# A change to a kernel

A Trainium2 kernel in Tile for eight cores. Each change is traced through the code before it is run; then its result is given, and at the end why.

## The inputs

From the reference program:

~~~python
D_MODEL = 2048
BATCH = 1
SEQ = 512
DEPTH = 1
CHUNK = 64
MEM_LEN = 256
H_A = 16
HKV_A = 2
G_A = H_A // HKV_A
HD_A = 64
WINDOW = 128
W_CH = WINDOW // CHUNK
H_B = 16
HD_B = 64
QBLK = 128
H_C = 4
HD_C = 256
NUM_BUCKETS = 32
MAX_DISTANCE = 128
A_Q = H_A * HD_A
A_KV = HKV_A * HD_A
B_W = H_B * HD_B
C_W = H_C * HD_C
N_BRANCH = 3
BRANCH_W = 1024
LN_EPS = 1e-5
SPLIT_SIZES = (A_Q, A_KV, A_KV, A_Q,
               B_W, B_W, B_W, H_B, B_W,
               C_W, C_W,
               N_BRANCH * D_MODEL)
N_IN = sum(SPLIT_SIZES)
kernel_name = "hybrid_swa_sink_fox_memxattn_deepnorm"
_drawn_inputs = setup_float32
def setup_float32(seed: int = 0) -> dict:
    key = jax.random.key(0)
    ks = jax.random.split(key, 16)
    beta = (8.0 * DEPTH) ** -0.25
    f32 = jnp.float32
    x = jax.random.normal(ks[0], (BATCH, SEQ, D_MODEL), f32)
    mem = jax.random.normal(ks[1], (BATCH, MEM_LEN, D_MODEL), f32)
    ln_in_g = 1.0 + 0.02 * jax.random.normal(ks[2], (D_MODEL,), f32)
    ln_in_b = 0.02 * jax.random.normal(ks[3], (D_MODEL,), f32)
    rel_table = 0.5 * jax.random.normal(ks[4], (NUM_BUCKETS, H_A), f32)
    col_scale = jnp.concatenate([
        jnp.ones((A_Q + A_KV,), f32), jnp.full((A_KV,), beta, f32), jnp.ones((A_Q + 2 * B_W,), f32),
        jnp.full((B_W,), beta, f32), jnp.ones((H_B + B_W + 2 * C_W + N_BRANCH * D_MODEL,), f32)])
    w_in = jax.random.normal(ks[5], (DEPTH, D_MODEL, N_IN), f32) * (D_MODEL ** -0.5) * col_scale
    b_gate = 0.02 * jax.random.normal(ks[6], (DEPTH, N_BRANCH, D_MODEL), f32)
    b_forget = jnp.linspace(1.0, 6.0, H_B, dtype=f32)[None, :] + 0.1 * jax.random.normal(ks[7], (DEPTH, H_B), f32)
    sinks = 0.5 * jax.random.normal(ks[8], (DEPTH, H_A), f32)
    mkv_scale = jnp.concatenate([jnp.ones((C_W,), f32), jnp.full((C_W,), beta, f32)])
    w_mem_kv = jax.random.normal(ks[9], (DEPTH, D_MODEL, 2 * C_W), f32) * (D_MODEL ** -0.5) * mkv_scale
    w_branch = jax.random.normal(ks[10], (DEPTH, N_BRANCH, BRANCH_W, D_MODEL), f32) * (BRANCH_W ** -0.5) * beta
    w_out = jax.random.normal(ks[11], (DEPTH, D_MODEL, D_MODEL), f32) * (D_MODEL ** -0.5) * beta
    ln_g = 1.0 + 0.02 * jax.random.normal(ks[12], (DEPTH, D_MODEL), f32)
    ln_b = 0.02 * jax.random.normal(ks[13], (DEPTH, D_MODEL), f32)
    return {"x": x, "mem": mem, "ln_in_g": ln_in_g, "ln_in_b": ln_in_b, "rel_table": rel_table,
            "w_in": w_in, "b_gate": b_gate, "b_forget": b_forget, "sinks": sinks,
            "w_mem_kv": w_mem_kv, "w_branch": w_branch, "w_out": w_out, "ln_g": ln_g, "ln_b": ln_b}
def setup_float32(seed=0):
    import zlib
    import numpy as np
    out = dict(_drawn_inputs(seed))
    spreads = {}
    factors = {'mem': 8.0,
     'ln_in_g': 2.772,
     'ln_in_b': 2.939,
     'rel_table': 8.0,
     'b_gate': 8.0,
     'b_forget': 147.072,
     'sinks': 200.0,
     'w_mem_kv': 8.0,
     'ln_g': 24.551,
     'ln_b': 23.453}
    for name, (base, spread) in spreads.items():
        noise = np.random.default_rng([zlib.crc32(name.encode()), seed]).standard_normal(out[name].shape)
        drawn = base * np.exp(spread * noise) if base else spread * noise
        out[name] = __import__('jax').numpy.asarray(drawn.astype(out[name].dtype))
    for name, factor in factors.items():
        out[name] = (out[name] * factor).astype(out[name].dtype)
    return out
def setup_inputs():
    return {k: jnp.asarray(v).astype(jnp.bfloat16) for k, v in setup_float32(0).items()}
~~~

## The kernel

This version passes the check below. Parts that the changes do not touch are left out, as marked.

~~~python
import numpy as np
from concourse import mybir
import concourse.bass as bass
BF = mybir.dt.bfloat16
F16 = mybir.dt.float16
F32 = mybir.dt.float32
ACT = mybir.ActivationFunctionType
ALU = mybir.AluOpType
AX = mybir.AxisListType
GROUPS = [list(range(8))]
AQ, AK, AV, AG = 0, 1024, 1152, 1280
BQ, BK, BV, BFO, BG = 2304, 3328, 4352, 5376, 5392
# ... lines 13 to 20 left out
def _consts():
# ... lines 22 to 28 left out
    s2 = np.where(q % 2 == 0, 1.0, -1.0).astype(np.float32)[:, None]
    selg = [
        ((p[:, None] // 64 == 0) & (p[:, None] % 64 == 32 * g + p[None, :] % 32)).astype(np.float32)
        for g in (0, 1)
    ]
    cmask = np.where(p[None, :] > p[:, None], NEG, 0.0).astype(np.float32)
    tri = (p[:, None] <= np.arange(512)[None, :]).astype(np.float32)
    oneh = np.zeros((128, 192), np.float32)
    for d, b in enumerate(_BUCKETS):
        oneh[b, d] = 1.0
    epsr = np.zeros((128, 8), np.float32)
    epsr[:, 1] = EPS
# ... lines 41 to 46 stand in the diff
    def __getattr__(self, name):
        f = getattr(self._eng, name)
        def call(*a, **k):
            r = f(*a, **k)
            if r is not None and hasattr(r, "ins"):
                self._tc.keep_in_program_order(r)
            return r
        return call
def kernel(tc, ins, outs):
    nc = tc.nc
    assert len(_BUCKETS) == 191
    out = outs[0]
    w = ins["w_in"][0].rearrange("(k p) c -> p k c", p=128)
    wm = ins["w_mem_kv"][0].rearrange("(k p) c -> p k c", p=128)
    wb = ins["w_branch"][0].rearrange("n (k p) c -> p n k c", p=128)
    wo = ins["w_out"][0].rearrange("(k p) c -> p k c", p=128)
    x = ins["x"][0]
    mem = ins["mem"][0]
    early_d = nc.inline_tensor(_consts()[0], name="early")
    late_d = nc.inline_tensor(_consts()[1], name="late")
    relv_d = nc.dram_tensor("relv", (2, 128, 192), F32)
    pe, ve, ac, po, sp = (_InOrder(tc, e) for e in (nc.tensor, nc.vector, nc.scalar, nc.gpsimd, nc.sync))
    import contextlib
    with contextlib.ExitStack() as es:
        cp = es.enter_context(tc.sbuf_pool(name="const", bufs=1))
        ep = es.enter_context(tc.sbuf_pool(name="ev", bufs=4))
        m2 = es.enter_context(tc.sbuf_pool(name="m2", bufs=12))
        m1 = es.enter_context(tc.sbuf_pool(name="m1", bufs=20))
        wp = es.enter_context(tc.sbuf_pool(name="wts", bufs=20))
        pacc = es.enter_context(tc.psum_pool(name="pacc", bufs=4))
        psc = es.enter_context(tc.psum_pool(name="psc", bufs=2))
        ptr = es.enter_context(tc.psum_pool(name="ptr", bufs=2))
        def acc(cols=512):
            return pacc.tile([128, cols], F32, tag="acc", name="acc")
        def big(shape, dt, name):
            return m2.tile(shape, dt, tag="t", name=name)
        def mid(shape, dt, name):
            return m1.tile(shape, dt, tag="t", name=name)
        def small(shape, name, dt=F32):
            return cp.tile(shape, dt, name=name)
        xt = big([128, 1024], BF, "xt")
        xsrc = x[:, :].rearrange("t (h c) -> h t c", h=2)
        for h in range(2):
# ... lines 90 to 108 stand in the diff
            return lambda k: t[:, k, :]
        def wload256(src, off, name):
            ts = []
            for i in range(2):
                t = wp.tile([128, 8, 256], BF, tag="w", name=f"{name}{i}")
                sp.dma_start(out=t[:], in_=src[:, 8 * i:8 * i + 8, bass.ds(off, 256)])
# ... lines 115 to 136 stand in the diff
            pe.matmul(ps[:, 0:2], sels[0], mv[:], start=True, stop=True, skip_group_check=True)
            for i in range(1, ns):
                pe.matmul(ps[:, 1 + i:2 + i], sels[i], mv[:, 0:1], start=True, stop=True, skip_group_check=True)
            mr = small([128, 1 + ns], name + "mr")
            ve.tensor_tensor(out=mr[:], in0=ps[:], in1=epsr[:, 0:1 + ns], op=ALU.add)
            ve.tensor_tensor(out=mr[:, 2:], in0=mr[:, 2:], in1=mr[:, 2:], op=ALU.mult)
            va = small([128, 1], name + "va")
            ve.tensor_reduce(out=va[:], in_=mr[:, 1:], op=ALU.add, axis=AX.X)
# ... lines 145 to 212 stand in the diff
            for q in range(4):
                sp.dma_start(out=t[32 * q:32 * q + 32, :], in_=src[q * 512:(q + 1) * 512].unsqueeze(0).to_broadcast([32, 512]))
            rows[nm] = t
        def evac(dst, scale=None):
            def f(ps):
                if scale is None:
                    ac.copy(dst, ps[:])
# ... lines 220 to 257 stand in the diff
        zf = zt[:].rearrange("p t h -> p (t h)")
        ve.tensor_scalar(out=zmin[:], in0=zf, scalar1=-1.0, scalar2=None, op0=ALU.mult)
        ve.tensor_tensor(out=zmin[:], in0=zmin[:], in1=zf, op=ALU.min)
        for t in range(4):
            th = mid([128, 256], F32, "th")
            ac.activation(th[:], pst[t][:, 0:256], ACT.Tanh, scale=0.5)
            ve.scalar_tensor_tensor(out=gate_ab[:, t, :], in0=th[:], scalar=1.0, in1=pst[t][:, 0:256], op0=ALU.add, op1=ALU.mult)
            ve.tensor_copy(bv[:, t, :], pst[t][:, 256:384])
        ez = small([128, 8], "ez")
        ac.activation(ez[:], zmin[:], ACT.Exp)
        lz = small([128, 8], "lz")
        ac.activation(lz[:], ez[:], ACT.Ln, bias=1.0)
        nl = small([128, 8], "nl")
        ve.tensor_scalar(out=nl[:], in0=zf, scalar1=0.0, scalar2=-1.0, op0=ALU.min, op1=ALU.mult)
        ve.tensor_tensor(out=nl[:], in0=nl[:], in1=lz[:], op=ALU.add)
        nlh = small([128, 8], "nlh", F16)
        ve.tensor_copy(nlh[:], nl[:])
        nll = small([128, 8], "nll", F16)
        ve.tensor_tensor(out=nll[:], in0=nl[:], in1=nlh[:], op=ALU.subtract)
        cmask = cp.tile([128, 128], BF, name="cmask")
        po.tensor_copy(cmask[:], late[:, 0:128])
        tri = cp.tile([128, 512], F16, name="tri")
        po.tensor_copy(tri[:], late[:, 128:640])
        rel_bc = small([32, 2], "rel_bc")
        po.tensor_copy(rel_bc[:], relt[:])
# ... lines 283 to 319 stand in the diff
            def f(ps):
                th = mid([128, 256], F32, "thc")
                ac.activation(th[:], ps[:], ACT.Tanh, scale=0.5)
                ve.scalar_tensor_tensor(out=gate_c[:, t, :], in0=th[:], scalar=1.0, in1=ps[:], op0=ALU.add, op1=ALU.mult)
            return f
        def mg_done(i):
            return lambda ps: ac.activation(thg[:, i, :], ps[:], ACT.Tanh, scale=0.5, bias=bgate[:, i:i + 1])
        wmg = {}
        def mg_gen(i):
            n, dt = i // 2, i % 2
            yield from ctype(lambda k: wmg[n](k, slice(dt * 128, dt * 128 + 128)), mg_done(i))
# ... lines 331 to 344 stand in the diff
        def fill(n):
            while n > 0:
                if cur[0] is None:
                    if not work:
                        return
                    cur[1], make = work.pop(0)
                    cur[0] = make()
                try:
                    n -= next(cur[0])
                except StopIteration:
                    cur[0] = None
        def need(name):
            while (cur[0] is not None and cur[1] == name) or any(w_[0] == name for w_ in work):
                fill(0.5)
        fill(4)
        adds = []
        for h in range(2):
            ps = psc.tile([128, 512], F32, tag="s", name="cumps")
            for s in range(4):
                for i, part in enumerate((nlh, nll)):
                    c = 2 * s + h
                    pe.matmul(ps[:, s * 128:512], part[:, c:c + 1].to_broadcast([128, 128]), tri[:, 0:512 - s * 128],
                              start=(s == 0 and i == 0), stop=(s == 3 and i == 1), skip_group_check=True)
            a = big([128, 512], F32, f"adds{h}")
            ac.copy(a[:], ps[:])
# ... lines 370 to 375 stand in the diff
            rv = mid([128, 192], F32, "relv")
            ac.copy(rv[:], ps[:])
            sp.dma_start(out=relv_d[h], in_=rv[:])
        bias0 = []
        for h in range(2):
            flat = relv_d[h].rearrange("p c -> (p c)")
            sk = flat[63:63 + 64 * 191].rearrange("(i c) -> i c", c=191)[:, 0:128]
            b0 = cp.tile([128, 128], F32, name=f"bias0{h}")
            sp.dma_start(out=b0[0:64, :], in_=sk)
            sp.dma_start(out=b0[64:128, :], in_=sk)
            bias0.append(b0)
        for n in (1, 0):
            wmg[n] = wload256(w, pid * 256 + (MG + n * 2048), f"wmg{n}")
        load_row("lig", ins["ln_in_g"])
        load_row("lib", ins["ln_in_b"])
        xqs = []
        for g in range(2):
            xq = mid([128, 512], BF, f"xq{g}")
            for q in range(4):
                sp.dma_start(out=xq[32 * q:32 * q + 32, :], in_=x[32 * g:32 * g + 32, q * 512:(q + 1) * 512])
            xqs.append(xq)
        wmg[2] = wload256(w, pid * 256 + (MG + 2 * 2048), "wmg2")
        load_row("lg", ins["ln_g"][0])
        load_row("lb", ins["ln_b"][0])
        wbr = []
        for n in (1, 0, 2):
            t = wp.tile([128, 8, 256], BF, tag="w", name=f"wbr{n}")
            sp.dma_start(out=t[:], in_=wb[:, n, :, bass.ds(pid * 256, 256)])
            wbr.append(t)
        wbr = [wbr[1], wbr[0], wbr[2]]
        wout = []
        for k in range(16):
            t = wp.tile([128, 2048], BF, tag="w", name=f"wout{k}")
            sp.dma_start(out=t[:], in_=wo[:, k, :])
            wout.append(t)
        nmax = small([128, 4, 2], "nmax")
        rsum = small([128, 4, 2], "rsum")
        rec = small([128, 4, 2], "rec")
        PB = []
        for qt in range(4):
            n = (qt + 1) * 128
            for h in range(2):
                hs_ = slice(h * 64, h * 64 + 64)
                ps = psc.tile([128, 512], F32, tag="s", name="sB")
                pe.matmul(ps[:, 0:n], bqT[hs_, qt * 128:(qt + 1) * 128], bkT[hs_, 0:n], start=True, stop=False, skip_group_check=True)
                pe.matmul(ps[:, n - 128:n], identb[:], cmask[:], start=False, stop=True, skip_group_check=True)
                sm = big([128, 512], F32, f"sm{h}")
                ve.tensor_tensor_reduce(out=sm[:, 0:n], in0=ps[:, 0:n], in1=adds[h][:, 0:n], scale=-1.0, scalar=1e38,
                                        op0=ALU.add, op1=ALU.min, accum_out=nmax[:, qt, h:h + 1])
# ... lines 425 to 431 left out
        def b_transpose(qt):
            nb = qt + 1
            pt = ptr.tile([128, 2, nb, 128], BF, tag="t", name="ptB")
            for h in range(2):
                for kt in range(nb):
                    pe.transpose(pt[:, h, kt, :], PB[2 * qt + h][:, kt * 128:(kt + 1) * 128], identb[:])
            ptb = big([128, 2, nb, 128], BF, f"ptb{qt}")
            if qt % 2 == 0:
                ve.tensor_copy(ptb[:], pt[:])
            else:
                ac.copy(ptb[:], pt[:])
            PTB[qt] = ptb
        def b_pv(qt):
            for h in range(2):
                for kt in range(qt + 1):
                    pe.matmul(oB[:, qt, h, :], PTB[qt][:, h, kt, :], bv[:, kt, h * 64:h * 64 + 64], start=kt == 0, stop=kt == qt, skip_group_check=True)
        b_transpose(0)
        b_transpose(1)
        fill(2)
        b_pv(0)
        b_transpose(2)
        fill(2)
        b_pv(1)
        b_transpose(3)
        fill(2)
        b_pv(2)
        fill(2)
        b_pv(3)
        ve.tensor_scalar(out=rsum[:], in0=rsum[:], scalar1=2.0, scalar2=None, op0=ALU.mult)
        ve.reciprocal(rec[:], rsum[:])
        tmpB = big([128, 8, 64], F32, "tmpB")
        gB = mid([128, 4, 128], BF, "gB")
        ve.tensor_tensor(out=tmpB[:], in0=oB[:].rearrange("p a b c -> p (a b) c"),
                         in1=rec[:].rearrange("p a b -> p (a b)").unsqueeze(2).to_broadcast([128, 8, 64]), op=ALU.mult)
        ve.tensor_tensor(out=gB[:], in0=tmpB[:].rearrange("p (a b) c -> p a (b c)", a=4), in1=gate_ab[:, :, 0:128], op=ALU.mult)
        fill(5)
        def gather(src_blocks, name):
            pt = ptr.tile([128, 4, 128], BF, tag="t", name=name + "pt")
            for i, b in enumerate(src_blocks):
                pe.transpose(pt[:, i, :], b, identb[:])
            mine = mid([128, 512], BF, name + "m")
            ve.tensor_copy(mine[:], pt[:].rearrange("p a b -> p (a b)"))
            every = ep.tile([128, 8, 512], BF, tag="e", name=name + "e")
            with tc.collective(replica_groups=GROUPS, shared_outs=[every[:]], sems=1) as cc:
                (recv,) = cc.sems
                inc = cc.remote_dma_broadcast_einops(every[:], mine[:], remote_sem=recv, repeat="R p f -> S p R f")
                cc.wait_inc(recv, inc, acquire=[every[:]])
# ... lines 479 to 485 stand in the diff
        sa = [big([128, 4, 128], F32, f"sa{h}") for h in range(2)]
        for h in range(2):
            hs_ = slice(h * 64, h * 64 + 64)
            ps = psc.tile([128, 4, 128], F32, tag="s", name="sA")
            for t in range(4):
                for e in range(2):
                    c = 2 * t + e
                    pe.matmul(ps[e * 64:e * 64 + 64, t, :], aqT[hs_, c * 64:c * 64 + 64], akT[hs_, c * 64:c * 64 + 128], start=True, stop=True, skip_group_check=True)
# ... lines 494 to 500 stand in the diff
        ve.tensor_tensor(out=sd[:], in0=snkb, in1=amx[:], op=ALU.subtract)
        ve.tensor_scalar(out=amx[:], in0=amx[:], scalar1=-1.0, scalar2=None, op0=ALU.mult)
        es_ = small([128, 2, 4], "es_")
        ac.activation(es_[:], sd[:], ACT.Exp)
        for h in range(2):
            for t in range(4):
                ac.activation(pa[:, h, t, :], sa[h][:, t, :], ACT.Exp, bias=amx[:, h, t:t + 1], accum_out=asum[:, h, t:t + 1])
        fill(20)
        pt = ptr.tile([128, 8, 128], BF, tag="t", name="ptA")
        for h in range(2):
            for t in range(4):
                pe.transpose(pt[:, h * 4 + t, :], pa[:, h, t, :], identb[:])
        pta = big([128, 8, 128], BF, "pta")
        ac.copy(pta[:], pt[:])
        fill(5)
        oA = psc.tile([128, 4, 2, 64], F32, tag="s", name="oA")
# ... lines 517 to 523 stand in the diff
        ve.reciprocal(arec[:].rearrange("p t h -> p h t"), asum[:])
        tmpA = big([128, 8, 64], F32, "tmpA")
        gA = mid([128, 4, 128], BF, "gA")
        ve.tensor_tensor(out=tmpA[:], in0=oA[:].rearrange("p a b c -> p (a b) c"),
                         in1=arec[:].rearrange("p a b -> p (a b)").unsqueeze(2).to_broadcast([128, 8, 64]), op=ALU.mult)
        ve.tensor_tensor(out=gA[:], in0=tmpA[:].rearrange("p (a b) c -> p a (b c)", a=4), in1=gate_ab[:, :, 128:256], op=ALU.mult)
# ... lines 530 to 535 stand in the diff
        pc = mid([128, 2, 256], BF, "pc")
# ... lines 537 to 543 stand in the diff
            ac.activation(pc[:, t, :], ps[:, t, :], ACT.Exp, bias=cmx[:, t:t + 1], accum_out=csum[:, t:t + 1])
        fill(8)
        pt = ptr.tile([128, 2, 2, 128], BF, tag="t", name="ptC")
        for t in range(2):
            for d in range(2):
                pe.transpose(pt[:, t, d, :], pc[:, t, d * 128:(d + 1) * 128], identb[:])
        ptc = mid([128, 2, 2, 128], BF, "ptc")
        ve.tensor_copy(ptc[:], pt[:])
        need("cg")
        fill(3)
        oC = psc.tile([128, 2, 256], F32, tag="s", name="oC")
        for t in range(2):
            for d in range(2):
                pe.matmul(oC[:, t, :], ptc[:, t, d, :], mv[:, d, :], start=d == 0, stop=d == 1, skip_group_check=True)
        crec = small([128, 2], "crec")
        ve.tensor_scalar(out=csum[:], in0=csum[:], scalar1=2.0, scalar2=None, op0=ALU.mult)
        ve.reciprocal(crec[:], csum[:])
        gC = mid([128, 2, 256], BF, "gC")
        for t in range(2):
            ve.scalar_tensor_tensor(out=gC[:, t, :], in0=oC[:, t, :], scalar=crec[:, t:t + 1], in1=gate_c[:, t, :], op0=ALU.mult, op1=ALU.mult)
        fill(6)
        eC = gather([gC[:, t, d * 128:(d + 1) * 128] for d in range(2) for t in range(2)], "eC")
        mrx = small([128, 2], "mrx")
        ve.tensor_copy(mrx[:, 0:1], xmean)
        ve.tensor_copy(mrx[:, 1:2], xr[:])
        hres = []
        for g in range(2):
            ps = psc.tile([128, 2], F32, tag="s", name="selps")
            pe.matmul(ps[:], selg[g], mrx[:], start=True, stop=True)
            mr = small([128, 2], f"mrg{g}")
            ve.tensor_copy(mr[:], ps[:])
            hr = big([128, 512], F32, f"hres{g}")
            ve.tensor_scalar(out=hr[:], in0=xqs[g][:], scalar1=mr[:, 0:1], scalar2=mr[:, 1:2], op0=ALU.subtract, op1=ALU.mult)
            ve.scalar_tensor_tensor(out=hr[:], in0=hr[:], scalar=ALPHA, in1=rows["lig"][:], op0=ALU.mult, op1=ALU.mult)
            ve.scalar_tensor_tensor(out=hr[:], in0=rows["lib"][:], scalar=ALPHA, in1=hr[:], op0=ALU.mult, op1=ALU.add)
            hres.append(hr)
        need("mg")
        mall = []
        for g in range(2):
            gs = slice(32 * g, 32 * g + 32)
            mine = mid([128, 8, 2, 32], BF, f"mm{g}")
            for dt in range(2):
                ds_ = slice(dt * 128, dt * 128 + 128)
                terms = []
                for n, e in ((1, eB), (0, eA), (2, eC)):
                    ps = acc(256)
# ... lines 590 to 595 left out
                        pe.matmul(ps[:], wbr[n][:, k, ds_], rhs, start=k == 0, stop=k == 7)
                    tm = mid([128, 8, 32], F32, f"term{n}")
                    ve.scalar_tensor_tensor(out=tm[:], in0=thg[:, 2 * n + dt, :].rearrange("p (a b) -> p a b", b=64)[:, :, gs], scalar=1.0,
                                            in1=ps[:].rearrange("p (a b) -> p a b", b=32), op0=ALU.add, op1=ALU.mult)
                    terms.append(tm)
                    if n == 0:
                        ve.tensor_tensor(out=terms[0][:], in0=terms[0][:], in1=terms[1][:], op=ALU.add)
                ve.tensor_tensor(out=mine[:, :, dt, :], in0=terms[0][:], in1=terms[2][:], op=ALU.add)
            ma = mid([128, 8, 64], BF, f"mall{g}")
            with tc.collective(replica_groups=GROUPS, shared_outs=[ma[:]], sems=1) as cc:
                (recv,) = cc.sems
# ... lines 607 to 622 stand in the diff
            ev = ep.tile([128, 8, 512], BF, tag="e", name=f"ev{g}")
            with tc.collective(replica_groups=GROUPS, shared_outs=[ev[:]], sems=1) as cc:
                (recv,) = cc.sems
                inc = cc.remote_dma_broadcast_einops(ev[:], yo[:], remote_sem=recv, repeat="R p f -> S p R f")
                cc.wait_inc(recv, inc, acquire=[ev[:]])
            ov = out[0].rearrange("(r a t) (q c) -> a q t r c", r=8, a=2, q=4)
            for q in range(4):
                sp.dma_start(out=ov[g, q], in_=ev[32 * q:32 * q + 32, :, :])
~~~

## The check

Each version is built for the chip and then run in the instruction-level simulator with its race detector on. The run must end, and the outputs must be finite and agree with the reference within bounds. A version can fail by a data race, a semaphore race, a deadlock, NaN or inf, wrong values, a read of memory that it has not written, or a refusal by the build. The simulator fills memory that was never written with NaN and refuses most reads of bytes that still belong to an earlier tile. Tile gives a tile its slot at its first write; tiles of one tag take their slots in the order in which the code first writes them, while other ready work may be reordered; a deadlock over slots is found when the kernel is built.

## Change 1, to the kernel above

~~~diff
--- before.py
+++ after.py
@@ -41,6 +41,10 @@
     early = np.concatenate([ident, same64, same64 * sgn, epsr], 1)
     late = np.concatenate([cmask, tri, oneh, selg[0], selg[1], same32, same32 * s1, same32 * s2, same32 * s1 * s2], 1)
     return early.astype(np.float32), late.astype(np.float32)
+KO = [0, 1, 2, 3, 8, 9, 10, 11, 4, 5, 6, 7, 12, 13, 14, 15]
+def _slot(k):
+    j = k % 8
+    return j // 4, 2 * (j % 4) + k // 8
 class _InOrder:
     def __init__(self, tc, eng):
         self._tc, self._eng = tc, eng
@@ -90,19 +94,14 @@
             (sp if h == 0 else ac).dma_start(out=xt[64 * h:64 * h + 64, :], in_=xsrc[h])
         early = cp.tile([128, 392], F32, name="early_s")
         sp.dma_start(out=early[:], in_=early_d[:, :])
-        vecs = cp.tile([38, 128], BF, name="vecs")
+        vecs = cp.tile([32, 128], BF, name="vecs")
         ac.dma_start(out=vecs[0:16, :], in_=ins["ln_in_g"].rearrange("(k p) -> k p", p=128))
         ac.dma_start(out=vecs[16:32, :], in_=ins["ln_in_b"].rearrange("(k p) -> k p", p=128))
-        memn = []
-        for m in range(2):
-            t = wp.tile([128, 2048], BF, tag="w", name=f"memn{m}")
-            sp.dma_start(out=t[:], in_=mem[m * 128:(m + 1) * 128, :])
-            memn.append(t)
         pid = nc.sync.partition_id()
         pidv = nc.vector.partition_id()
-        for n in range(3):
-            sp.dma_start(out=vecs[32 + 2 * n:34 + 2 * n, :],
-                         in_=ins["b_gate"][0, n:n + 1, bass.ds(pid * 256, 256)].rearrange("o (a p) -> (o a) p", p=128))
+        memn = wp.tile([128, 2048], BF, tag="w", name="memn")
+        sp.dma_start(out=memn[:], in_=mem[bass.ds((pid % 2) * 128, 128), :])
+        bgv = cp.tile([6, 128], BF, name="bgv")
         def wload(src, off, name):
             t = wp.tile([128, 16, 128], BF, tag="w", name=name)
             sp.dma_start(out=t[:], in_=src[:, :, bass.ds(off, 128)])
@@ -115,22 +114,18 @@
                 ts.append(t)
             return lambda k, c: ts[k // 8][:, k % 8, c]
         hd_c = pid // 2
-        kvh = pid // 4
         wmk = wload256(wm, hd_c * 256, "wmk")
         wbk = wload(w, pid * 128 + BK, "wbk")
         identf = early[:, 0:128]
         mhalf = small([128, 1], "mhalf")
         ve.memset(mhalf[:], -0.5)
-        avT = cp.tile([128, 576], BF, name="avT")
-        ve.memset(avT[64:128, 0:64], 0.0)
         akT = cp.tile([128, 576], BF, name="akT")
         ve.memset(akT[:, 0:64], 0.0)
+        avs = cp.tile([128, 8, 64], BF, name="avs")
+        ve.memset(avs[0:64, 0, :], 0.0)
         epsr = early[:, 384:392]
-        def rstats(src, sels, nchunk, name):
+        def rstats(bn, sels, name):
             ns = len(sels)
-            bn = small([128, nchunk, 6], name + "bn")
-            for i in range(nchunk):
-                ve.bn_stats(out=bn[:, i, :], in_=src[:, i * 512:(i + 1) * 512])
             mv = small([128, 2], name + "mv")
             ve.bn_aggr(out=mv[:], in_=bn[:])
             ps = psc.tile([128, 1 + ns], F32, tag="s", name=name + "ps")
@@ -145,68 +140,70 @@
             r = small([128, 1], name + "rs")
             po.tensor_tensor(out=r[:], in0=va[:], in1=mhalf[:], op=ALU.pow)
             return mr[:, 0:1], r
-        xmean, xr = rstats(xt, [early[:, 128:256], early[:, 256:384]], 2, "lx")
+        lxbn = small([128, 2, 6], "lxbn")
+        for i in range(2):
+            ve.bn_stats(out=lxbn[:, i, :], in_=xt[:, i * 512:(i + 1) * 512])
+        xmean, xr = rstats(lxbn, [early[:, 128:256], early[:, 256:384]], "lx")
         identb = cp.tile([128, 128], BF, name="identb")
         ve.tensor_copy(identb[:], identf)
         identh = cp.tile([128, 128], F16, name="identh")
         ve.tensor_copy(identh[:], identf)
-        pv = ptr.tile([128, 38], BF, tag="t", name="pv")
-        pe.transpose(pv[:], vecs[:], identb[0:38, 0:38])
-        gb = cp.tile([128, 38], BF, name="gb")
+        pv = ptr.tile([128, 32], BF, tag="t", name="pv")
+        pe.transpose(pv[:], vecs[:], identb[0:32, 0:32])
+        gb = cp.tile([128, 32], BF, name="gb")
         ac.copy(gb[:], pv[:])
         xn = big([128, 1024], F16, "xn")
-        ve.tensor_scalar(out=xn[:], in0=xt[:], scalar1=xmean, scalar2=xr[:], op0=ALU.subtract, op1=ALU.mult)
-        memT = ep.tile([128, 16, 256], BF, tag="e", name="memT")
-        def mem_transposes(m, gg):
+        hT = [cp.tile([128, 8, 8, 64], F16, name=f"hT{i}") for i in range(2)]
+        hown = [cp.tile([128, 8, 64], F16, name=f"hsb{i}") for i in range(2)]
+        for i in range(2):
+            ve.tensor_scalar(out=xn[:, i * 512:(i + 1) * 512], in0=xt[:, i * 512:(i + 1) * 512], scalar1=xmean, scalar2=xr[:], op0=ALU.subtract, op1=ALU.mult)
+            pxt = psc.tile([128, 4, 2, 64], F16, tag="s", name="pxt")
+            for j in range(4):
+                pe.transpose(pxt[:, j].rearrange("p a b -> p (a b)"), xn[:, i * 512 + j * 128:i * 512 + (j + 1) * 128], identh[:])
+            hs = mid([128, 8, 64], F16, f"hs{i}")
+            gsl = gb[:, 0:16].rearrange("p (h j) -> p j h", h=2)[:, 4 * i:4 * i + 4].unsqueeze(3).to_broadcast([128, 4, 2, 64])
+            bsl = gb[:, 16:32].rearrange("p (h j) -> p j h", h=2)[:, 4 * i:4 * i + 4].unsqueeze(3).to_broadcast([128, 4, 2, 64])
+            ve.tensor_tensor(out=hs[:].rearrange("p (j h) t -> p j h t", h=2), in0=pxt[:], in1=gsl, op=ALU.mult)
+            ve.tensor_tensor(out=hown[i][:].rearrange("p (j h) t -> p j h t", h=2), in0=hs[:].rearrange("p (j h) t -> p j h t", h=2), in1=bsl, op=ALU.add)
+        memT = wp.tile([128, 16, 128], BF, tag="w", name="memT")
+        for gg in range(2):
             pm = ptr.tile([128, 8, 128], BF, tag="t", name="pm")
             for j in range(8):
                 k = gg * 8 + j
-                pe.transpose(pm[:, j, :], memn[m][:, k * 128:(k + 1) * 128], identb[:])
-            ac.copy(memT[:, gg * 8:gg * 8 + 8, m * 128:(m + 1) * 128], pm[:])
-        mem_transposes(0, 0)
-        pxt = psc.tile([128, 8, 128], F16, tag="s", name="pxt")
-        for j in range(8):
-            pe.transpose(pxt[:, j, :], xn[:, j * 128:(j + 1) * 128], identh[:])
-        hT = [cp.tile([128, 8, 8, 64], F16, name=f"hT{i}") for i in range(2)]
-        hown = []
-        for hf in range(2):
-            hs = mid([128, 8, 64], F16, f"hs{hf}")
-            hs2 = mid([128, 8, 64], F16, f"hsb{hf}")
-            gsl = gb[:, hf * 8:hf * 8 + 8].unsqueeze(2).to_broadcast([128, 8, 64])
-            bsl = gb[:, 16 + hf * 8:16 + hf * 8 + 8].unsqueeze(2).to_broadcast([128, 8, 64])
-            ve.tensor_tensor(out=hs[:], in0=pxt[:, :, hf * 64:hf * 64 + 64], in1=gsl, op=ALU.mult)
-            ve.tensor_tensor(out=hs2[:], in0=hs[:], in1=bsl, op=ALU.add)
-            hown.append(hs2)
+                pe.transpose(pm[:, j, :], memn[:, k * 128:(k + 1) * 128], identb[:])
+            ac.copy(memT[:, gg * 8:gg * 8 + 8, :], pm[:])
         with tc.collective(replica_groups=GROUPS, shared_outs=[hT[0][:], hT[1][:]], sems=2) as cc:
             incs = [cc.remote_dma_broadcast_einops(hT[i][:], hown[i][:], remote_sem=cc.sems[i], repeat="R p k f -> S p k R f") for i in range(2)]
             for i in range(2):
                 cc.wait_inc(cc.sems[i], incs[i], acquire=[hT[i][:]])
         t1cols = [(BG, 128, 0), (AG, 128, 128), (BV, 128, 256), (BFO, 2, 384)]
-        wt1 = []
         with nc.allow_non_contiguous_dma(reason="two forget columns"):
-            for i in range(4):
+            wt1 = [None] * 4
+            for i in (0, 2, 1, 3):
                 t = wp.tile([128, 4, 386], BF, tag="w", name=f"wt1{i}")
                 if i == 0:
                     ve.tensor_copy(t[0:1, 0, 0:1], hown[1][0:1, 0, 0:1])
                 for off, wd, o in t1cols:
                     sp.dma_start(out=t[:, :, o:o + wd], in_=w[:, 4 * i:4 * i + 4, bass.ds(pid * wd + off, wd)])
-                wt1.append(t)
+                wt1[i] = t
+        wbq = wload(w, pid * 128 + BQ, "wbq")
+        bfg = cp.tile([128, 2], BF, name="bfg")
+        sp.dma_start(out=bfg[:], in_=ins["b_forget"][0:1, bass.ds(pid * 2, 2)].to_broadcast([128, 2]))
+        late = wp.tile([128, 640], F32, tag="w", name="late_s")
+        sp.dma_start(out=late[:], in_=late_d[:, 0:640])
         late2 = cp.tile([128, 960], F32, name="late2_s")
         sp.dma_start(out=late2[:], in_=late_d[:, 640:1600])
-        bfg = cp.tile([128, 2], BF, name="bfg")
-        sp.dma_start(out=bfg[:], in_=ins["b_forget"][0:1, bass.ds(pid * 2, 2)].to_broadcast([128, 2]))
         snk = cp.tile([128, 2], BF, name="snk")
         sp.dma_start(out=snk[:], in_=ins["sinks"][0:1, bass.ds(pid * 2, 2)].to_broadcast([128, 2]))
         relt = cp.tile([32, 2], BF, name="relt")
         with nc.allow_non_contiguous_dma(reason="two table columns"):
             sp.dma_start(out=relt[:], in_=ins["rel_table"][:, bass.ds(pid * 2, 2)])
-        wbq = wload(w, pid * 128 + BQ, "wbq")
-        late = wp.tile([128, 640], F32, tag="w", name="late_s")
-        sp.dma_start(out=late[:], in_=late_d[:, 0:640])
+        for n in range(3):
+            sp.dma_start(out=bgv[2 * n:2 * n + 2, :],
+                         in_=ins["b_gate"][0, n:n + 1, bass.ds(pid * 256, 256)].rearrange("o (a p) -> (o a) p", p=128))
         waq = wload(w, pid * 128 + AQ, "waq")
-        wakv = wp.tile([128, 16, 128], BF, tag="w", name="wakv")
-        for i, off in enumerate((AK, AV)):
-            sp.dma_start(out=wakv[:, :, 64 * i:64 * i + 64], in_=w[:, :, bass.ds(kvh * 64 + off, 64)])
+        wakv = wload256(w, AK, "wakv")
+        wmv = wload256(wm, hd_c * 256 + 1024, "wmv")
         rows = {}
         def load_row(nm, src):
             t = cp.tile([128, 512], BF, name=nm)
@@ -220,38 +217,37 @@
                 else:
                     ac.mul(dst, ps[:], scale)
             return f
-        def group(ps_ap, lhs, rhs, ks, n, ps=None, done=None):
+        def group(ps_ap, lhs, rhs, ks, ps=None, done=None):
             for k in ks:
-                pe.matmul(ps_ap, lhs(k), rhs(k), start=k == 0, stop=k == n - 1, skip_group_check=True)
+                pe.matmul(ps_ap, lhs(k), rhs(k), start=k == KO[0], stop=k == KO[15], skip_group_check=True)
                 yield 1
             if done:
                 done(ps)
         def run(g):
             for _ in g:
                 pass
-        mem_transposes(0, 1)
-        mem_transposes(1, 0)
-        mem_transposes(1, 1)
-        mk = cp.tile([128, 2, 256], F16, name="mk")
-        for t in range(2):
-            ps = acc(256)
-            run(group(ps[:], lambda k: wmk(k, slice(t * 128, (t + 1) * 128)), lambda k: memT[:, k, :], range(16), 16, ps, evac(mk[:, t, :])))
+        mkv = cp.tile([128, 512], F16, name="mkv")
+        for t in range(2):
+            ps = acc(128)
+            run(group(ps[:], lambda k: wmk(k, slice(t * 128, (t + 1) * 128)), lambda k: memT[:, k, :], KO, ps, evac(mkv[:, t * 128:(t + 1) * 128])))
         def hmov(k):
-            return hT[k // 8][:, k % 8, :, :].rearrange("p r f -> p (r f)")
+            i, sl = _slot(k)
+            return hT[i][:, sl, :, :].rearrange("p r f -> p (r f)")
         def hsta(k, t):
-            return hT[k // 8][:, k % 8, 2 * t:2 * t + 2, :].rearrange("p r f -> p (r f)")
+            i, sl = _slot(k)
+            return hT[i][:, sl, 2 * t:2 * t + 2, :].rearrange("p r f -> p (r f)")
         def ctype(lhs, done):
             ps = acc()
-            yield from group(ps[:], lhs, hmov, range(16), 16, ps, done)
+            yield from group(ps[:], lhs, hmov, KO, ps, done)
         bkT = mid([128, 512], BF, "bkT")
         run(ctype(wbk, evac(bkT[:])))
         gate_ab = big([128, 4, 256], BF, "gate_ab")
         bv = cp.tile([128, 4, 128], BF, name="bv")
         zt = small([128, 4, 2], "zt")
         pst = [acc(386) for _ in range(4)]
-        for i in range(4):
+        for i in (0, 2, 1, 3):
             for t in range(4):
-                run(group(pst[t][:], lambda k: hsta(k, t), lambda k: wt1[i][:, k % 4, :], range(4 * i, 4 * i + 4), 16))
+                run(group(pst[t][:], lambda k: hsta(k, t), lambda k: wt1[i][:, k % 4, :], range(4 * i, 4 * i + 4)))
         for t in range(4):
             ve.tensor_tensor(out=zt[:, t, :], in0=pst[t][:, 384:386], in1=bfg[:], op=ALU.add)
         zmin = small([128, 8], "zmin")
@@ -283,37 +279,74 @@
         snkf = small([128, 2], "snkf")
         po.tensor_copy(snkf[:], snk[:])
         bgate = small([128, 6], "bgate")
-        po.tensor_scalar(out=bgate[:], in0=gb[:, 32:38], scalar1=0.5, scalar2=None, op0=ALU.mult)
         oneh = late2[:, 0:192]
         selg = [late2[:, 192:320], late2[:, 320:448]]
         selq = [late2[:, 448 + 128 * i:576 + 128 * i] for i in range(4)]
         bqT = mid([128, 512], BF, "bqT")
         run(ctype(wbq, evac(bqT[:], 0.125)))
-        wmv = wload256(wm, hd_c * 256 + 1024, "wmv")
         wcq = wload256(w, hd_c * 256 + CQ, "wcq")
         wcg = wload256(w, hd_c * 256 + CG, "wcg")
         hTca = ep.tile([128, 2, 8, 256], F16, tag="e", name="hTc")
         hTc = [hTca[:, i] for i in range(2)]
         aqT = mid([128, 512], BF, "aqT")
-        avs = cp.tile([128, 2, 4, 64], BF, name="avs")
-        mv = cp.tile([128, 2, 256], BF, name="mv")
+        mk = cp.tile([128, 2, 2, 128], F16, name="mk")
+        mv = cp.tile([128, 2, 256], F16, name="mv")
         cqT = cp.tile([128, 2, 256], F16, name="cqT")
         gate_c = cp.tile([128, 2, 256], BF, name="gate_c")
         thg = cp.tile([128, 6, 512], F16, name="thg")
-        def akv_done(ps):
-            ac.copy(akT[0:64, 64:576], ps[0:64, :])
-            ve.tensor_copy(avT[64:128, 64:576], ps[64:128, :])
-            ac.copy(akT[64:128, 64:576], ps[0:64, :])
-        def av_transposes():
-            pt = ptr.tile([128, 2, 4, 64], BF, tag="t", name="ptAV")
-            for e in range(2):
-                for t in range(4):
-                    pe.transpose(pt[:, e, t, :], avT[64:128, 128 * t + 64 * e:128 * t + 64 * e + 128], identb[64:128, 64:128])
-            ve.tensor_copy(avs[:], pt[:])
+        def akv():
+            ps = acc(256)
+            for j in range(8):
+                for i in range(2):
+                    k = KO[8 * i + j]
+                    pe.matmul(ps[64 * i:64 * i + 64, :], hown[i][:, _slot(k)[1], :], wakv(k, slice(0, 256)), start=j == 0, stop=j == 7,
+                              tile_position=(0, 64 * i), skip_group_check=True)
+                yield 0.5
+            hi = mid([64, 256], F32, "akhi")
+            ac.copy(hi[:], ps[64:128, :])
+            mine = mid([64, 256], BF, "akmine")
+            ve.tensor_tensor(out=mine[:], in0=ps[0:64, :], in1=hi[:], op=ALU.add)
+            every = wp.tile([64, 8, 256], BF, tag="w", name="akve")
+            with tc.collective(replica_groups=GROUPS, shared_outs=[every[:]], sems=1) as cc:
+                (recv,) = cc.sems
+                inc = cc.remote_dma_broadcast_einops(every[:], mine[:], remote_sem=recv, repeat="R p f -> S p R f")
+                cc.wait_inc(recv, inc, acquire=[every[:]])
+            akve.append(every)
+        akve = []
+        def akv_pick():
+            kv = (pidv // 4) * 64
+            akd = big([64, 8, 2, 64], BF, "akd")
+            for d in range(2):
+                ve.tensor_copy(akd[:, :, d, :], akve[0][:, :, bass.ds(kv, 64)])
+            ve.tensor_copy(avs[64:128, :, :], akve[0][:, :, bass.ds(kv + 128, 64)])
+            ve.tensor_copy(avs[0:64, 1:8, :], akve[0][:, 0:7, bass.ds(kv + 128, 64)])
+            return akd
+        def ak_transposes(akd):
+            pt = ptr.tile([128, 8, 64], BF, tag="t", name="ptAK")
+            for c in range(8):
+                pe.transpose(pt[:, c, :], akd[:, c].rearrange("p a b -> p (a b)"), identb[0:64, 0:64])
+            ve.tensor_copy(akT[:, 64:576], pt[:].rearrange("p a b -> p (a b)"))
+        def mv_gen():
+            ps = acc(256)
+            for k in KO:
+                pe.matmul(ps[:], memT[:, k, :], wmv(k, slice(0, 256)), start=k == KO[0], stop=k == KO[15], skip_group_check=True)
+                yield 0.5
+            ac.copy(mkv[:, 256:512], ps[:])
+            every = ep.tile([128, 8, 512], F16, tag="e", name="mkve")
+            with tc.collective(replica_groups=GROUPS, shared_outs=[every[:]], sems=1) as cc:
+                (recv,) = cc.sems
+                inc = cc.remote_dma_broadcast_einops(every[:], mkv[:], remote_sem=recv, repeat="R p f -> S p R f")
+                cc.wait_inc(recv, inc, acquire=[every[:]])
+            mkve.append(every)
+        mkve = []
+        def mkv_pick():
+            two = mkve[0][:, bass.ds((pidv // 2) * 2, 2), :]
+            ve.tensor_copy(mk[:].rearrange("p d r t -> p r d t"), two[:, :, 0:256].rearrange("p r (d t) -> p r d t", d=2))
+            ve.tensor_copy(mv[:], two[:, :, 256:512])
         def half(lhs, rhs, done):
             ps = acc(256)
-            for k in range(16):
-                pe.matmul(ps[:], lhs(k), rhs(k), start=k == 0, stop=k == 15, skip_group_check=True)
+            for k in KO:
+                pe.matmul(ps[:], lhs(k), rhs(k), start=k == KO[0], stop=k == KO[15], skip_group_check=True)
                 yield 0.5
             done(ps)
         def cgate_done(t):
@@ -331,14 +364,13 @@
         ts = [slice(0, 128), slice(128, 256)]
         work = [
             ("aq", lambda: ctype(waq, evac(aqT[:], 0.125))),
-            ("akv", lambda: ctype(lambda k: wakv[:, k, :], akv_done)),
-            ("mv", lambda: half(lambda k: memT[:, k, ts[0]], lambda k: wmv(k, slice(0, 256)), evac(mv[:, 0, :]))),
-            ("mv", lambda: half(lambda k: memT[:, k, ts[1]], lambda k: wmv(k, slice(0, 256)), evac(mv[:, 1, :]))),
+            ("akv", akv),
+            ("mv", mv_gen),
         ]
         for t in range(2):
-            work.append(("cq", lambda t=t: half(lambda k: wcq(k, ts[t]), lambda k: hTc[k // 8][:, k % 8, :], evac(cqT[:, t, :], 0.0625))))
-        for t in range(2):
-            work.append(("cg", lambda t=t: half(lambda k: hTc[k // 8][:, k % 8, ts[t]], lambda k: wcg(k, slice(0, 256)), cgate_done(t))))
+            work.append(("cq", lambda t=t: half(lambda k: wcq(k, ts[t]), lambda k: hTc[_slot(k)[0]][:, _slot(k)[1], :], evac(cqT[:, t, :], 0.0625))))
+        for t in range(2):
+            work.append(("cg", lambda t=t: half(lambda k: hTc[_slot(k)[0]][:, _slot(k)[1], ts[t]], lambda k: wcg(k, slice(0, 256)), cgate_done(t))))
         for i in (2, 3, 0, 1, 4, 5):
             work.append(("mg", lambda i=i: mg_gen(i)))
         cur = [None, None]
@@ -370,6 +402,9 @@
             adds.append(a)
         for i in range(2):
             ve.tensor_copy(hTc[i], hT[i][:].rearrange("p k r f -> p k (r f)")[:, :, bass.ds((pidv % 2) * 256, 256)])
+        pb_ = ptr.tile([128, 6], BF, tag="t", name="pbg")
+        pe.transpose(pb_[:], bgv[:], identb[0:6, 0:6])
+        ve.tensor_scalar(out=bgate[:], in0=pb_[:], scalar1=0.5, scalar2=None, op0=ALU.mult)
         for h in range(2):
             ps = psc.tile([128, 192], F32, tag="s", name="relps")
             pe.matmul(ps[:], rel_bc[:, h:h + 1].to_broadcast([32, 128]), oneh[0:32, :], start=True, stop=True)
@@ -479,7 +514,10 @@
             return every
         eB = gather([gB[:, t, :] for t in range(4)], "eB")
         need("akv")
+        akd = akv_pick()
         fill(4)
+        ak_transposes(akd)
+        fill(3)
         amx = small([128, 2, 4], "amx")
         asum = small([128, 2, 4], "asum")
         pa = big([128, 2, 4, 128], BF, "pa")
@@ -494,7 +532,6 @@
             ve.tensor_tensor(out=sa[h][:], in0=ps[:], in1=bias0[h][:].unsqueeze(1).to_broadcast([128, 4, 128]), op=ALU.add)
             ve.memset(sa[h][0:64, 0, 0:64], NEG)
             ve.tensor_reduce(out=amx[:, h, :], in_=sa[h][:], op=ALU.max, axis=AX.X)
-        av_transposes()
         snkb = snkf[:].unsqueeze(2).to_broadcast([128, 2, 4])
         ve.tensor_tensor(out=amx[:], in0=amx[:], in1=snkb, op=ALU.max)
         sd = small([128, 2, 4], "sd")
@@ -517,7 +554,7 @@
         for t in range(4):
             for h in range(2):
                 for e in range(2):
-                    pe.matmul(oA[e * 64:e * 64 + 64, t, h, :], pta[:, h * 4 + t, e * 64:e * 64 + 64], avs[:, e, t, :], start=True, stop=True, skip_group_check=True)
+                    pe.matmul(oA[e * 64:e * 64 + 64, t, h, :], pta[:, h * 4 + t, e * 64:e * 64 + 64], avs[:, 2 * t + e, :], start=True, stop=True, skip_group_check=True)
         arec = small([128, 4, 2], "arec")
         ve.tensor_tensor(out=asum[:], in0=asum[:], in1=es_[:], op=ALU.add)
         ve.tensor_scalar(out=asum[:], in0=asum[:], scalar1=2.0, scalar2=None, op0=ALU.mult)
@@ -530,6 +567,7 @@
         fill(6)
         eA = gather([gA[:, t, :] for t in range(4)], "eA")
         need("cq")
+        mkv_pick()
         fill(3)
         cmx = small([128, 2], "cmx")
         csum = small([128, 2], "csum")
@@ -537,7 +575,7 @@
         ps = psc.tile([128, 2, 256], F32, tag="s", name="sC")
         for t in range(2):
             for d in range(2):
-                pe.matmul(ps[:, t, :], cqT[:, d, t * 128:(t + 1) * 128], mk[:, d, :], start=d == 0, stop=d == 1, skip_group_check=True)
+                pe.matmul(ps[:, t, :], cqT[:, d, t * 128:(t + 1) * 128], mk[:, d].rearrange("p r t -> p (r t)"), start=d == 0, stop=d == 1, skip_group_check=True)
         ve.tensor_reduce(out=cmx[:], in_=ps[:], op=ALU.max, axis=AX.X)
         ve.tensor_scalar(out=cmx[:], in0=cmx[:], scalar1=-1.0, scalar2=None, op0=ALU.mult)
         for t in range(2):
@@ -607,16 +645,30 @@
                 inc = cc.remote_dma_broadcast_einops(ma[:], mine[:].rearrange("p s d f -> p s (d f)"), remote_sem=recv, rearrange="R p S f -> S p R f")
                 cc.wait_inc(recv, inc, acquire=[ma[:]])
             mall.append(ma)
-        for g in range(2):
-            ps = acc()
-            for k in range(16):
+        accs = []
+        def out_mm(g, ks, cols):
+            for k in ks:
                 R, dt = k // 2, k % 2
                 for q in range(4):
-                    pe.matmul(ps[32 * q:32 * q + 32, :], mall[g][:, R, dt * 32:dt * 32 + 32], wout[k][:, q * 512:(q + 1) * 512],
+                    pe.matmul(accs[g][32 * q:32 * q + 32, cols], mall[g][:, R, dt * 32:dt * 32 + 32], wout[k][:, q * 512 + cols.start:q * 512 + cols.stop],
                               start=k == 0, stop=k == 15, tile_position=(0, 32 * q), skip_group_check=True)
-            y = big([128, 512], F32, f"y{g}")
-            ve.scalar_tensor_tensor(out=y[:], in0=ps[:], scalar=0.5, in1=hres[g][:], op0=ALU.mult, op1=ALU.add)
-            ym, yr = rstats(y, selq, 1, f"ly{g}")
+        def out_y(g, y, bn, i, cols):
+            ve.scalar_tensor_tensor(out=y[:, cols], in0=accs[g][:, cols], scalar=0.5, in1=hres[g][:, cols], op0=ALU.mult, op1=ALU.add)
+            ve.bn_stats(out=bn[:, i, :], in_=y[:, cols])
+        ys = [big([128, 512], F32, f"y{g}") for g in range(2)]
+        bns = [small([128, 1, 6], "lybn0"), small([128, 2, 6], "lybn1")]
+        accs.append(acc())
+        out_mm(0, range(16), slice(0, 512))
+        out_y(0, ys[0], bns[0], 0, slice(0, 512))
+        accs.append(acc())
+        out_mm(1, range(16), slice(0, 256))
+        for g in range(2):
+            y = ys[g]
+            if g == 1:
+                out_y(1, y, bns[1], 0, slice(0, 256))
+                out_mm(1, range(16), slice(256, 512))
+                out_y(1, y, bns[1], 1, slice(256, 512))
+            ym, yr = rstats(bns[g], selq, f"ly{g}")
             ve.scalar_tensor_tensor(out=y[:], in0=y[:], scalar=ym, in1=rows["lg"][:], op0=ALU.subtract, op1=ALU.mult)
             yo = mid([128, 512], BF, f"yo{g}")
             ve.scalar_tensor_tensor(out=yo[:], in0=y[:], scalar=yr[:], in1=rows["lb"][:], op0=ALU.mult, op1=ALU.add)
~~~

### Trace

**Step 1. Hunks in order.**
- `KO`, `_slot` give a new feature-block order.
- `vecs` shrinks to 32 rows. `memn` becomes one tile of tag "w" with 128 rows chosen by `pid % 2`. `bgv` is new.
- `avT` goes and `avs` [128,8,64] comes, with its padding memset.
- `rstats` takes ready `bn`.
- `xn`, `pxt` (tag "s"), `hown` are made in two halves. `memT` moves from tag "e" to tag "w".
- `wt1` loads in order 0,2,1,3. `wakv` becomes `wload256` tiles, and the `wmv` load moves up behind it.
- `group`, `ctype`, `hmov`, `hsta` follow `KO`. `mkv` holds the local key half.
- `akv`, `akv_pick`, `ak_transposes`, `mv_gen`, `mkv_pick` are new, with two collectives: `akve` on tag "w" [64,8,256], `mkve` on tag "e".
- The work list is changed, and a `bgv` transpose is added.
- The picks are called after `need("akv")` and `need("cq")`. oA and sC indices change.
- The output product for g=1 is cut into two column halves.

**Step 2. Does the feature permutation agree everywhere?** Partition 64h+t of `xt` holds feature 1024h+c. With c = 512i+128j+p, the block is k = 8h+4i+j. `hown[i]` puts it at slot 2j+h. `_slot(0)` = (0,0); `_slot(9)` has j=1, giving (0, 2+1=3), and indeed h=1, i=0, j=1 gives slot 3. `_slot(15)` has j=7, giving (1, 6+1=7); h=1, i=1, j=3 gives 7. `gsl` views the 16 columns as (h j), takes j from 4i to 4i+4, and lays them out j h, so the gains match. The first eight entries of `KO` have i=0 and the last eight i=1. Start at 0 and stop at 15 are its first and last. For `pst`, loading order 0,2,1,3 gives k 0-3, 8-11, 4-7, 12-15, again 0 first and 15 last. The mapping holds.

**Step 3. `pxt` and `bgv`.** `pxt` is F16, 4·2·64 = 512 elements, 1 KiB, one bank. Each transpose writes 128 elements from an aligned start, so the pairwise word writes of the Trainium skill's PSUM page land in place. The `bgv` transpose writes 6 columns, an even count. `bgate` is written before `fill` reaches any mg work: only `fill(4)` comes earlier, and aq alone has 16 units.

**Step 4. `akv` arithmetic.** `wload256(w, AK)` covers columns 1024 to 1279, keys then values for both KV heads. For j=0, i=0 the product goes to partitions 0-63 with start; i=1 goes to 64-127 with start. The PSUM page says that `first_mm` clears only the quadrants written, so neither group clears the other. Steps j=1..7 accumulate, and j=7 stops. The halves are added through `hi`, which leaves one PSUM input on the Vector instruction. The pick uses `(pidv // 4) * 64` and +128: right columns. `avs[0:64, 1:8]` takes ranks 0-6, `avs[64:128]` ranks 0-7, and slot 0's low half is the memset zero. `avs[:, 2t+e]` has previous chunk then own chunk, as `akT` columns c·64 to c·64+128 do.

**Step 5. Memory branch.** Core pid projects half `pid % 2` for head `pid // 2`. Ranks 2(pid//2) and the next carry the two halves; `mk` becomes [p, d, r, t] and `mv` [p, r, c]. These agree with the sC and oC reads. `mkve` takes an "e" slot with hTc, eB and eA, which makes four. eC needs one freed, and `need("cg")` stands before it, with hTc's last readers traced.

**Step 6. Tag "w": is there a slot for each tile in first-write order?** The pool has 20 buffers. Each tile is at most 4096 B (`akve`: 8·256·2 = 4096), so size is no problem. The order of first writes is:
- memn 1, wmk 2-3, wbk 4, memT 5, wt1 6-9, wbq 10, late 11, waq 12
- wakv 13-14, wmv 15-16, wcq 17-18, wcg 19-20
- wmg[1] 21-22, wmg[0] 23-24, wmg[2] 25-26
- wbr 27-29, wout 30-45.

Where does `akve` fall? It is written inside `akv`, which is traced when `fill` reaches it. Before the wout loop the printed code has only `fill(4)`, consuming 4 of aq's 16 units. The blocks between (adds, hTc, bgv, relv, bias0, loads) contain no fill. So `akve` is tile 46, after wout15.

**Step 7. What must be free before wout15 and `akve`?** The three wbr are read in the term products, and the sixteen wout in `out_mm`, both after `need("mg")`. That makes 19 tiles held. When wout15 is written, at most one other tile may be live, so at least five of the six wmg tiles must have been released. When `akve` takes the last slot, all of tiles 1-26 must be released, both tiles of `wmg[2]` included.

**Step 8. When do the wmg readers run?** They are the matmuls of `mg_gen`, order i = 2,3,0,1,4,5. Work units ahead of mg: aq 16, akv 4, mv 8, cq 16, cg 16, total 60; mg itself is 96. Before `ak_transposes` the printed fills are 4, then 2 four times, then 5, then what `need("akv")` requires, then 4: about 21 units. Lines 425-431 are left out and may fill more. Reaching the end of mg would take 156 units in all, and `need("cg")` and `need("mg")` later would then have nothing to do. On the printed lines, mg matmuls are traced after `ak_transposes(akd)`.

**Step 9. Can the Tensor queue get past that transpose?** `pe` is an `_InOrder` wrapper, which calls `keep_in_program_order` for every instruction. `ak_transposes` reads `akd`, which `akv_pick` copies from `akve[0]`, which the broadcast fills, which needs the `akve` slot. The loop is: `akve` slot waits for wout15 to be placed and for `wmg` releases; `wmg` releases wait for mg matmuls; those stand behind `ak_transposes` on the Tensor queue; it waits for `akve`. In the earlier version nothing on tag "w" was first written after wout15, so wout loads could wait for mg harmlessly. Could `akve` be placed before the wout loads as other ready work? No: tiles of one tag are first written in code order.

**Step 10. Remaining places.** In the g=1 output product, `start=k == 0` for columns 256-512 clears bits of the bank after columns 0-256 are complete; only bits are cleared, and finished data stays. The two bn_stats chunks of 256 are equal in size. `accs[0]` and `accs[1]` are separate tiles, thus separate banks. No fault there.

**Step 11. Weighing.** Layout, indices and accumulation close. The slot cycle on tag "w" does not depend on timing and would be met while the kernel is built, before any value is computed. The one reserve is the number of units filled in the unprinted lines. The forecast is a deadlock over slots, with `akve` behind the wout tiles.

Verdict before the run: it deadlocks (chance of passing: 9 in 100).

### Result

The version deadlocked.

~~~text
concourse.bass_interp.DeadlockException: Deadlock detected!
Tile wout7_579 (needed by I-580, InstDMACopy from kernel.py::54) is waiting for a slot of tag 'w' of pool 'wts' (bufs=20); all of that tag's slots are held by wbr0_561, wbr1_559, wbr2_563, wcg0_458, wcg1_460, wcq0_454, wcq1_456, wmg00_521, wmg01_523, wmg10_517, wmg11_519, wmg20_545, wmg21_547, wout0_565, wout1_567, wout2_569, wout3_571, wout4_573, wout5_575, wout6_577.
If the tiles on a line above must be live at the same time, raise bufs= for their tag or give some of them another tag.
Core 0, ins I-582, InstDMACopy from kernel.py::54 deadlocked waiting for instruction I-580, InstDMACopy from kernel.py::54 to start in instruction I-582
Core 0, ins I-584, InstDMACopy from kernel.py::54 deadlocked waiting for instruction I-582, InstDMACopy from kernel.py::54 to start in instruction I-584
Core 0, ins I-691, InstRemoteDMABroadcastHostgenTriggerAnt from kernel.py::310 deadlocked waiting for instruction I-596, InstDMACopy from kernel.py::54 to start in instruction I-691
Core 0, ins I-693, InstRemoteDMABroadcastHostgenTriggerAnt from kernel.py::312 deadlocked waiting for instruction I-691, InstRemoteDMABroadcastH
~~~

## Why change 1 failed

Another version passed the same check. Against the failing version:

~~~diff
--- before.py
+++ after.py
@@ -75,7 +75,7 @@
         cp = es.enter_context(tc.sbuf_pool(name="const", bufs=1))
         ep = es.enter_context(tc.sbuf_pool(name="ev", bufs=4))
         m2 = es.enter_context(tc.sbuf_pool(name="m2", bufs=12))
-        m1 = es.enter_context(tc.sbuf_pool(name="m1", bufs=20))
+        m1 = es.enter_context(tc.sbuf_pool(name="m1", bufs=18))
         wp = es.enter_context(tc.sbuf_pool(name="wts", bufs=20))
         pacc = es.enter_context(tc.psum_pool(name="pacc", bufs=4))
         psc = es.enter_context(tc.psum_pool(name="psc", bufs=2))
@@ -306,7 +306,7 @@
             ac.copy(hi[:], ps[64:128, :])
             mine = mid([64, 256], BF, "akmine")
             ve.tensor_tensor(out=mine[:], in0=ps[0:64, :], in1=hi[:], op=ALU.add)
-            every = wp.tile([64, 8, 256], BF, tag="w", name="akve")
+            every = cp.tile([64, 8, 256], BF, name="akve")
             with tc.collective(replica_groups=GROUPS, shared_outs=[every[:]], sems=1) as cc:
                 (recv,) = cc.sems
                 inc = cc.remote_dma_broadcast_einops(every[:], mine[:], remote_sem=recv, repeat="R p f -> S p R f")
~~~

The message reports a slot cycle on tag "w". The 20 holders are `wbr` (3), `wcg` (2), `wcq` (2), `wmg` (6) and `wout0` to `wout6` (7).

In first-write order `wout7` is tile 37, so 17 of the 36 tiles before it must be released. The holders are tiles 17 to 36, so only 16 have been. Tile 17, `wcq0`, is read by the "cq" matmuls, and the last of these are traced after `ak_transposes(akd)`. The printed fills end inside "mv", which precedes "cq" in `work`, and `wcq` being held when the build stops shows that the left-out lines do not change this.

`pe` keeps program order, so those matmuls stand behind the transposes. The transposes read `akd`, which `akv_pick` copies from `akve[0]`, which the broadcast fills. `every = wp.tile(...)` puts that buffer on tag "w", first written after `wout15`. Tiles of one tag are first written in code order, a rule from the stated check.

The message shows the rest of the chain: I-582 waits for I-580 and I-584 for I-582. The `wout` loads are numbered in steps of two from I-580 for `wout7`, so I-596 is the `wout15` load. I-691 waits for it and comes from line 310, the `with tc.collective` line just below `every = wp.tile(...)` at 309. I-693, from the `akve` broadcast at line 312, waits for I-691.

The repair is `every = cp.tile([64, 8, 256], BF, name="akve")`. The buffer leaves the tag, the broadcast no longer follows the wout loads, and the cycle is cured, not silenced. The other differing line lowers `m1` from 20 to 18 buffers, which adds no slot to any tag and so cannot be the cure. The earlier kernel wrote nothing on tag "w" after `wout15`.

On a chip. The build stops while the instructions are being ordered, so no program exists and nothing reaches a chip.

The trace in hindsight. The forecast was right, and steps 6 and 9 decided it: `akve` is tile 46, and the in-order Tensor queue closes the loop.

Step 8 is false in "about 21 units". The printed fills before `need("akv")` give 4 + 8 + 5 = 17. That call brings the total to 20.5, since its last `fill(0.5)` finds `akv` exhausted and takes one step of "mv", and `fill(4)` brings it to 24.5. Left-out lines may add more, and `wmv` being absent from the holders suggests that they do.

Step 9 names "`wmg` releases" as the link. They are indeed needed for `wout15` and `akve`, but the build stops earlier, at `wout7`, for want of `wcq0`.

Step 8's reserve about lines 425-431 is settled: even with them, the `wcq` tiles still had reads outstanding. The value checks in steps 2 to 5 and 10 are supported by the passing version, which keeps those lines.

To carry over. When a change puts a late-written buffer on a tag whose earlier tiles are prefetched weights, number the first writes. Then check that no release needed before it stands, on an in-order engine, behind a reader of that buffer.
